# A change to a kernel

A Trainium2 kernel in raw Bass. Each change is traced through the code before it is run; then its result is given, and at the end why.

## The inputs

From the reference program:

~~~python
D_MODEL = 1024
BATCH = 1
SEQ = 256
DEPTH = 1
F32 = jnp.float32
RMS_EPS = 1e-6
N_ATTN_HEADS = 8
ATTN_HEAD_DIM = 64
ATTN_W = N_ATTN_HEADS * ATTN_HEAD_DIM
IDX_HEADS = 16
IDX_DIM = 32
IDX_Q = IDX_HEADS * IDX_DIM
TOPK_MAX = 256
Q_BLOCK = 64
N_BUCKETS = 32
MAX_DISTANCE = 128
RWKV_HEADS = 8
RWKV_HEAD = 64
RWKV_W = RWKV_HEADS * RWKV_HEAD
DECAY_LORA = 64
ICLR_LORA = 64
GATE_LORA = 128
RWKV_IN = 3 * RWKV_W + DECAY_LORA + ICLR_LORA + GATE_LORA
GN_EPS = 64e-5
RWKV_START = 3 * ATTN_W + IDX_Q + IDX_DIM + IDX_HEADS
N_IN = RWKV_START + RWKV_IN + 2 * D_MODEL
IN_SPLITS = (ATTN_W, 2 * ATTN_W, 3 * ATTN_W, 3 * ATTN_W + IDX_Q,
             3 * ATTN_W + IDX_Q + IDX_DIM, RWKV_START,
             RWKV_START + RWKV_IN, RWKV_START + RWKV_IN + D_MODEL)
RWKV_SPLITS = (RWKV_W, 2 * RWKV_W, 3 * RWKV_W, 3 * RWKV_W + DECAY_LORA,
               3 * RWKV_W + DECAY_LORA + ICLR_LORA)
N_EXPERTS = 64
N_GROUPS = 8
TOPK_GROUPS = 4
MOE_TOPK = 8
EXPERT_FF = 256
def setup_inputs(seed=0):
    out = dict(first_inputs(seed))
    for name, value in second_inputs(seed + 1).items():
        if name != "x":
            out[name + "_2"] = value
    return out
def setup_inputs(seed=0):
    import zlib
    import numpy as np
    out = dict(_drawn_inputs(seed))
    spreads = {}
    factors = {'k_k': 5.738,
     'k_a': 5.149,
     'lnx_g': 5.054,
     'lnx_b': 5.701,
     'ev_norm_2': 2.919,
     'diff_lq1_2': 8.0,
     'diff_subln_2': 5.138,
     'mla_g_cq_2': 8.0,
     'mla_g_ckv_2': 8.0,
     'od_norm_2': 6.136,
     'xa_norm_2': 8.0,
     'xa_mem_norm_2': 8.0,
     'final_norm_2': 2.819}
    for name, (base, spread) in spreads.items():
        noise = np.random.default_rng([zlib.crc32(name.encode()), seed]).standard_normal(out[name].shape)
        drawn = base * np.exp(spread * noise) if base else spread * noise
        out[name] = jnp.asarray(drawn.astype(out[name].dtype))
    for name, factor in factors.items():
        out[name] = (out[name] * factor).astype(out[name].dtype)
    return out
~~~

## The kernel

This version passes the check below. Parts that the changes do not touch are left out, as marked.

~~~python
import math
from contextlib import ExitStack
import numpy as np
import concourse.bass as bass
from concourse import mybir
F32 = mybir.dt.float32
FR = mybir.dt.float32r
I32 = mybir.dt.int32
ACT = mybir.ActivationFunctionType
ALU = mybir.AluOpType
AX = mybir.AxisListType
P = 128
S = 256
TT = S // P
D = 1024
DC = D // P
DH = 64
QH = 8
# ... lines 19 to 21 left out
C = 64
NC = S // C
NE = 64
FF = 256
EC = FF // P
CAP = 64
FIXED, WIDE, WHOLE, TWINS, UNITS = 4, 4, 28, 16, 46
NOVF = UNITS // 2
NBLK = FIXED + WIDE + WHOLE + TWINS + NOVF
GRP = 8
LEAD = GRP - FIXED
# ... lines 33 to 35 left out
BIG = 1.0e30
TAKEN = -3.0e38
DECAY = math.exp(-0.5)
# ... lines 39 to 44 stand in the diff
_at = 0
for _name, _rows in COLS:
    COL[_name] = _at
# ... lines 48 to 68 left out
BLOCKS = block_order()
# ... lines 70 to 75 left out
def first_rows():
    rows, n = [], 0
    for kind, i in BLOCKS:
# ... lines 79 to 106 left out
    for n, (kind, i) in enumerate(BLOCKS):
        for half in range(2):
# ... lines 109 to 134 left out
class Stage:
    def __init__(self, nc, name):
        self.nc, self.name = nc, name
        self.ctx = ExitStack()
# ... lines 139 to 148 left out
        for sem in self.sems:
# ... lines 150 to 152 left out
    def sbuf(self, name, shape, dtype=F32):
        return self.ctx.enter_context(self.nc.sbuf_tensor(f"{self.name}_{name}", shape, dtype))
    def sem(self, name):
        sem = self.ctx.enter_context(self.nc.semaphore(f"{self.name}_{name}"))
        self.sems.append(sem)
        return sem
    def block(self):
        return self.nc.Block()
class Chain:
    def __init__(self, eng, sem):
        self.eng, self.sem, self.n = eng, sem, 0
    def step(self, ins):
        self.n += 1
        ins.then_inc(self.sem, 1)
        self.eng.wait_ge(self.sem, self.n)
        return ins
class Weights:
    def __init__(self, nc, ctx):
        self.slots = ctx.enter_context(nc.sbuf_tensor("weight_ring", [P, RING, SLOT], F32))
        self.landed = [ctx.enter_context(nc.semaphore(f"weights_landed_{i}")) for i in range(RING)]
        self.filled = ctx.enter_context(nc.semaphore("banks_filled"))
        self.n_filled = 0
        self.done_at = {}
        self.items = []
        self.index = {}
        self.issued = 0
        self.chosen = self.chosen_ready = None
        self.chosen_seen = False
        self.held = self.expert = None
    def plan(self, stage, key, source, chunks, cols):
        self.index[key] = len(self.items)
        self.items.append((stage, source, chunks, cols))
    def view(self, key):
        n = self.index[key]
        _, _, chunks, cols = self.items[n]
# ... lines 188 to 191 left out
    def load(self, sp, n):
        _, source, chunks, cols = self.items[n]
        if n >= RING:
            sp.wait_ge(self.filled, self.done_at[n - RING])
        dst = self.slots[:, n % RING, 0:chunks * cols].rearrange("p (c n) -> p c n", c=chunks)
# ... lines 197 to 208 left out
class Hybrid:
    def __init__(self, nc, dram, out):
        self.nc, self.dram, self.out = nc, dram, out
        self.ctx = ExitStack()
        self.layer, self.scan, self.mixing, self.shifts = ExitStack(), ExitStack(), ExitStack(), ExitStack()
        self.psum = self.ctx.enter_context(nc.psum_tensor("psum", [P, 8, 512], F32))
        self.w = Weights(nc, self.ctx)
        self.fetched = [self.ctx.enter_context(nc.semaphore(f"rows_{i}_fetched")) for i in range(8)]
# ... lines 217 to 220 left out
    def plan_weights(self):
        d, w = self.dram, self.w
        def wide(stage, name, src, rows_by_chunk, c0, ncols, step=None):
            rows = src.shape[0]
            nk = rows // P
            step = step or SLOT // nk
            how = "(c p) n -> p c n" if rows_by_chunk else "(p c) n -> p c n"
            for i in range(0, ncols, step):
                n = min(step, ncols - i)
                w.plan(stage, (name, i // step), src.rearrange(how, p=P)[:, :, c0 + i:c0 + i + n], nk, n)
        z = d["w_in"][0]
        ada = d["ada_w"][0].rearrange("(p c) n -> p c n", p=P)
# ... lines 233 to 243 stand in the diff
        wide("z", "w_v", z, False, W_V, 512)
        wide("z", "w_iq", z, False, W_IQ, 512)
        wide("dsa", "w_ga", z, False, W_GA, D)
# ... lines 247 to 251 left out
        wide("moe", "sh_gate", d["sh_gate"][0], False, 0, FF)
        wide("moe", "sh_up", d["sh_up"][0], False, 0, FF)
        wide("moe", "sh_down", d["sh_down"][0], True, 0, D)
        def expert(s, h, name, how, chunks, cols):
            kind, i = BLOCKS[s]
# ... lines 257 to 284 left out
        for i in range(2):
            stage = f"layer{i}"
# ... lines 287 to 294 left out
    def weight_loads(self, block, name):
# ... lines 296 to 299 left out
        done = set(names[:names.index(name) + 1]) if name in names else self.finished
# ... lines 301 to 313 left out
    def products(self, name, units):
# ... lines 315 to 326 left out
        with Stage(nc, name) as st:
            filled, base = w.filled, w.n_filled
            drained = {"act": st.sem("drained_by_act"), "dve": st.sem("drained_by_dve")}
            steps = {"act": st.sem("act_steps"), "dve": st.sem("dve_steps")}
            n = {"act": 0, "dve": 0}
            done = {}
# ... lines 333 to 345 left out
            def halves(t, item):
                _, _, chunks, cols = w.items[w.index[items[item]]]
# ... lines 348 to 364 left out
            with nc.Block() as block:
# ... lines 366 to 388 left out
                def drains(eng, who):
                    chain = Chain(eng, steps[who])
                    upto = splits(eng, who)
                    if first_split < len(items):
                        for i, (a, b) in enumerate(parts):
                            if who == "act":
                                nc.scalar.activation(oh[:, a:b], operand[:, a:b], ACT.Copy).then_inc(op_high, 1)
# ... lines 396 to 400 left out
                    for i, u in enumerate(units):
                        upto(u["item"] + 1)
                        if u["engine"] == who:
                            eng.wait_ge(filled, base + i + 1)
                            if u["order"] > 1:
                                eng.wait_ge(drained[who], u["order"] - 1)
                            u["drain"](eng, self.psum[:, i % BANKS, :], chain).then_inc(drained[who], 1)
# ... lines 408 to 413 left out
    def start(self):
        nc, d, w, ps = self.nc, self.dram, self.w, self.psum
# ... lines 416 to 418 left out
        self.ident = K("identity", [P, P])
# ... lines 420 to 423 left out
        self.rwT = K("rwkv_out", [P, 4, S], self.mixing)
        self.blockones = K("head_block_ones", [P, P], self.mixing)
# ... lines 426 to 429 left out
        self.levels = K("level_masks", [P, 6, C], self.scan, "right")
        self.pair = K("pair_masks", [P, 2, C], self.scan, "right")
        self.restart = K("chunk_restart", [P, S], self.scan, "right")
# ... lines 433 to 438 stand in the diff
            c1, gain = st.sbuf("c_silu", [P, DC]), st.sbuf("gain", [P, DC])
            stat, sq = st.sbuf("stat", [P, 8]), st.sbuf("square", [P, TT, D])
            diag, factor = st.sbuf("diagonal", [P, TT, P]), st.sbuf("factor", [P, S])
            m4, cols = st.sbuf("modulation_rows", [P, 512]), st.sbuf("modulation_columns", [P, 2, DC])
            (c_landed, ident_landed, x_landed, gain_landed, bias_landed, strict_landed, rows_landed) = (st.sem(x) for x in (
                "c_landed", "identity_landed", "x_landed", "gain_landed", "bias_landed", "strict_landed", "rows_landed"))
            (silu, repeated, x_turned, rows_turned, rows_copied, half_sum, summed, rooted, diag_made, spread, m4_made, cols_turned, cols_made,
             steps, normed, act_done) = (st.sem(x) for x in (
                 "silu_done", "c_repeated", "x_turned", "rows_turned", "rows_copied", "half_summed", "summed", "rooted", "diagonal_made",
                 "factors_spread", "modulation_rows_made", "columns_turned", "columns_made", "dve_steps", "normed", "features_by_act"))
# ... lines 449 to 459 left out
            base = w.n_filled
# ... lines 461 to 463 left out
            with nc.Block() as block:
                self.weight_loads(block, "mod1")
                @block.scalar
                def _(act):
                    act.dma_start(c1[:], d["c"][0].rearrange("(p c) -> p c", p=P)).then_inc(c_landed, 16)
                    act.dma_start(self.ident[:], d["c_ident"]).then_inc(ident_landed, 16)
                    for t in range(TT):
                        act.dma_start(self.x[:, t, :], d["x"][0, t * P:(t + 1) * P, :]).then_inc(x_landed, 16)
                    act.dma_start(self.brow[:], d["ada_b"][0].rearrange("(j n) -> j n", n=512)).then_inc(bias_landed, 16)
# ... lines 473 to 477 left out
                    nc.scalar.activation(sq[:, 1, :], self.x[:, 1, :], ACT.Square, accum_out=stat[:, 1:2]).then_inc(half_sum, 1)
# ... lines 479 to 481 left out
                    nc.scalar.activation(stat[:, 2:4], stat[:, 0:2], ACT.Sqrt).then_inc(rooted, 1)
                    for name, n in COLS:
                        src = d[name]
                        src = src[0] if name != "r_k" else src[0].rearrange("h e -> (h e)")
                        act.dma_start(rows[COL[name]:COL[name] + n, :], src.rearrange("(r p) -> r p", p=P)).then_inc(rows_landed, 16)
# ... lines 487 to 490 left out
                    for c in range(4, DC):
                        nc.scalar.activation(self.hT[:, c, :], self.hT[:, c, :], ACT.Identity, bias=cols[:, 0, c:c + 1],
                                             scale=cols[:, 1, c:c + 1]).then_inc(act_done, 1)
                    act.wait_ge(act_done, 4)
                @block.tensor
                def _(pe):
                    pe.wait_ge(ident_landed, 16)
                    pe.wait_ge(x_landed, 16 * TT)
                    for c in range(DC):
                        for t in range(TT):
                            o = (c % 2) * S + t * P
                            mm = nc.tensor.transpose(ps[:, c // 2, o:o + P], self.x[:, t, bass.DynSlice(c, P, DC)], self.ident[:, :])
# ... lines 503 to 505 left out
                    for k in range(DC):
                        self.matvec(pe, ("mod1", k), 4, k)
                        if k == 4:
                            pe.wait_ge(diag_made, TT)
                            pe.wait_ge(strict_landed, 16)
# ... lines 511 to 523 stand in the diff
                @block.vector
                def _(dve):
                    v, ch = nc.vector, Chain(dve, steps)
                    dve.wait_ge(ident_landed, 16)
                    v.tensor_copy(self.pick[:], self.ident[0:12, 0:12].unsqueeze(2).to_broadcast([12, 12, 32])).then_inc(repeated, 1)
                    dve.wait_ge(silu, 1)
                    v.tensor_copy(self.c32[:], c1[:].unsqueeze(2).to_broadcast([P, DC, 32])).then_inc(repeated, 1)
                    dve.wait_ge(x_landed, 16 * TT)
                    ch.step(v.tensor_tensor_reduce(out=sq[:, 0, :], in0=self.x[:, 0, :], in1=self.x[:, 0, :], scale=1.0, scalar=0.0,
# ... lines 533 to 536 left out
                    self.inverse_root(dve, ch, rooted, 1, stat[:, 0:2], stat[:, 2:4], stat[:, 4:6])
                    for t in range(TT):
                        v.tensor_scalar(diag[:, t, :], self.ident[:], stat[:, 2 + t:3 + t], None, ALU.mult).then_inc(diag_made, 1)
                    dve.wait_ge(spread, 1)
                    ch.step(v.tensor_copy(factor[:], ps[:, 5, 0:S]))
                    dve.wait_ge(x_turned, 1)
                    for b in range(4):
                        v.tensor_tensor(self.hT[:, 2 * b:2 * b + 2, :], ps[:, b, :].rearrange("p (c s) -> p c s", c=2),
                                        factor[:].unsqueeze(1).to_broadcast([P, 2, S]), ALU.mult).then_inc(normed, 1)
                    dve.wait_ge(normed, 4)
                    dve.wait_ge(w.filled, base + DC)
# ... lines 548 to 554 stand in the diff
                    for c in range(4):
                        ch.step(v.tensor_scalar(self.hT[:, c, :], self.hT[:, c, :], cols[:, 1, c:c + 1], cols[:, 0, c:c + 1],
                                                ALU.mult, ALU.add))
                    dve.wait_ge(rows_turned, 1)
                    v.tensor_copy(self.col[:], ps[:, 7, 0:NCOL]).then_inc(rows_copied, 1)
                    dve.wait_ge(rows_copied, 1)
    def matvec(self, pe, key, bank, k):
# ... lines 562 to 575 stand in the diff
        return self.col[p0:p1, at:at + 1]
    def count_unit(self, j, layer=0):
        w = self.w
        w.n_filled += 1
        w.done_at[w.index[(("xa_wkv", layer), j)]] = w.n_filled
        return w.n_filled
    def norm(self, name, x, dst, gain_dram, modulate=None, out_dram=None, tokens=None, normed=None, also=None):
        nc = self.nc
        with Stage(nc, name) as st:
            g = st.sbuf("gain", [P, D])
            y = st.sbuf("normed", [P, TT, D]) if normed is None else normed
            done = tokens if tokens is not None else y
            stat = st.sbuf("stat", [P, 8])
            landed, stored = st.sem("gain_landed"), st.sem("stored")
            half_sum, summed, rooted, ready, turned = (st.sem(s) for s in ("half_summed", "summed", "rooted", "ready", "turned"))
            drained, steps = {"act": st.sem("drained_by_act"), "dve": st.sem("drained_by_dve")}, st.sem("dve_steps")
            with nc.Block() as block:
                self.weight_loads(block, name)
                def drain(eng, who, copy):
                    for b in range(0 if who == "dve" else 1, 4, 2):
                        eng.wait_ge(turned, b + 1)
                        copy(dst[:, 2 * b:2 * b + 2, :],
                             self.psum[:, b, :].rearrange("p (c s) -> p c s", c=2)).then_inc(drained[who], 1)
                    eng.wait_ge(drained[who], 2)
                @block.scalar
                def _(act):
                    act.dma_start(g[:], gain_dram.partition_broadcast(P)).then_inc(landed, 16)
# ... lines 603 to 607 left out
                    nc.scalar.activation(stat[:, 2:4], stat[:, 0:2], ACT.Sqrt).then_inc(rooted, 1)
                    if out_dram is not None:
                        for t in range(TT):
                            act.wait_ge(ready, t + 1)
                            act.dma_start(out_dram[:, t, :], y[:, t, :]).then_inc(stored, 16)
                        act.wait_ge(stored, 16 * TT)
                    if dst is not None:
                        drain(act, "act", lambda out, src: nc.scalar.activation(out, src, ACT.Copy))
# ... lines 616 to 651 left out
    def hold(self, bank, n):
        for _ in range(n):
            self.nc.tensor.matmul(self.psum[:, bank, 0:S], self.ident[:, :], self.strict[:, 0, :], start=True, stop=True)
    def norm_twice(self, loads, early):
        nc, ps, d = self.nc, self.psum, self.dram
        x, dst = self.x, self.hT
        with Stage(nc, "ev_norm") as st:
            g, gc, ge = st.sbuf("gain", [P, D]), st.sbuf("gain_columns", [P, DC]), st.sbuf("even_gain_columns", [P, DC])
            y, sq, stat = st.sbuf("gained", [P, TT, D]), st.sbuf("square", [P, D]), st.sbuf("stat", [P, 16])
# ... lines 661 to 733 left out
    def to_features(self, key, item_chunks, actT, nk, m0, dst, engine, first=True, last=True, func=None, cols=P):
# ... lines 735 to 745 left out
    def to_tokens(self, key, actT, nk, c0, ncols, dst, engine, first=True, last=True):
# ... lines 747 to 771 left out
        for nm, dst in (("w_q", self.qT), ("w_k", self.kT)):
# ... lines 773 to 779 left out
    def rwkv(self):
        nc = self.nc
        with ExitStack() as keep:
            def T(name, shape):
                return keep.enter_context(nc.sbuf_tensor("rw_" + name, shape, F32))
            SC = [P, 4, S]
            gate, bonus, A, R, V, yT = (T(n, SC) for n in ("gate", "bonus", "A", "R", "V", "yT"))
# ... lines 787 to 795 left out
    def rwkv_prepare(self, gate, bonus, A, B, K, R, V, t1, pend):
        nc, col, w, ps = self.nc, self.column, self.w, self.psum
        SC = [P, 4, S]
        N = len(ZR_ORDER)
        with Stage(nc, "rwprep") as st:
# ... lines 801 to 804 left out
            iclr, pp, pprev = bonus, cum, decay
            stay, keep_k = st.sbuf("one_less_mu", [P, 14]), st.sbuf("one_less_k_a", [P, 4])
            (op_high, op_low, high_made, low_made, scaled, shifted, steps, columns_made, inputs_made, lora_filled, norm_filled,
             bonus_filled, decay_made, iclr_made, k_factor_made, squares_made, norms_made, cum_made, before_made, powers_made,
             products_made, rows_copied) = (st.sem(x) for x in (
                 "operand_high_made", "operand_low_made", "weights_high_made", "weights_low_made", "units_scaled", "units_shifted",
                 "dve_steps", "columns_made", "lora_inputs_made", "lora_filled", "norms_filled", "bonus_filled", "decay_made",
# ... lines 812 to 823 stand in the diff
            def halves(buf, t):
                return buf[:, t % 2, :].rearrange("p (c n) -> p c n", c=DC)
            def two(bank):
                return ps[:, bank, :].rearrange("p (c s) -> p c s", c=2)
            def quarter(b0, c):
                return ps[:, b0 + c // 2, (c % 2) * S:(c % 2 + 1) * S]
            with nc.Block() as block:
                self.weight_loads(block, "mod2")
                @block.tensor
                def _(pe):
                    def unit(t):
                        if t >= 3:
                            pe.wait_ge(shifted, t - 2)
                        if t == 0:
                            w.arrived(pe, ("w_zr", ZR_ORDER[0]))
                            wv = w.view(("w_zr", ZR_ORDER[0]))
# ... lines 840 to 846 left out
                        for j in range(2):
                            for k in range(DC):
                                for i, (a, b) in enumerate(ways):
# ... lines 850 to 855 left out
                                                  small[lo:hi, chunk, :], start=True, stop=True)
                        mm.then_inc(lora_filled, 1)
                    def head_sums(b0, sem):
# ... lines 859 to 885 stand in the diff
                    def high(t):
                        w.arrived(act, ("w_zr", ZR_ORDER[t]))
                        if t >= 3:
                            act.wait_ge(w.filled, done[t - 2])
                        a.activation(halves(wh, t), w.view(("w_zr", ZR_ORDER[t])), ACT.Copy).then_inc(high_made, 1)
                    def scale(t):
                        act.wait_ge(w.filled, done[t])
                        for j in range(2):
                            c = 2 * ZR_ORDER[t] + j
                            last = a.activation(dst[ZR_ORDER[t]][:, j, :], ps[:, t % 3, j * S:(j + 1) * S], ACT.Copy,
                                                scale=stay[:, c:c + 1])
                        last.then_inc(scaled, 1)
                    for lo, hi in parts:
                        a.activation(oh[:, lo:hi], self.hT[:, lo:hi], ACT.Copy).then_inc(op_high, 1)
# ... lines 900 to 933 left out
                    for b in range(2):
                        last = a.activation(t1[:, 2 * b:2 * b + 2, :], two(5 + b), ACT.Sqrt)
# ... lines 936 to 940 left out
                    act.wait_ge(before_made, 1)
                    act.wait_ge(powers_made, 1)
                    a.activation(pp[:], cum[:], ACT.Exp, scale=-DECAY).then_inc(powers_made, 1)
# ... lines 944 to 950 stand in the diff
                def _(dve):
                    v, ch = nc.vector, Chain(dve, steps)
                    def low(t):
                        dve.wait_ge(high_made, t)
                        v.tensor_tensor(halves(wl, t), w.view(("w_zr", ZR_ORDER[t])), halves(wh, t).bitcast(F32),
                                        ALU.subtract).then_inc(low_made, 1)
                    def shift(t):
                        dve.wait_ge(scaled, t + 1)
                        for j in range(2):
                            c = 2 * ZR_ORDER[t] + j
# ... lines 961 to 1019 left out
    def rwkv_chunks(self, head, B, K, V, BK, pend, gate, bonus, yT):
        nc = self.nc
        W = QH * DH
        with Stage(nc, "rwchunk") as st:
# ... lines 1024 to 1028 left out
            filled, act_done, steps = st.sem("filled"), st.sem("act_done"), st.sem("dve_steps")
# ... lines 1030 to 1098 left out
            with ExitStack() as scope, nc.Block() as block:
# ... lines 1100 to 1102 left out
                def product(b, a, x, sem):
                    for h in range(QH):
                        for lo in (0, C):
                            rows = slice(lo, lo + C)
# ... lines 1107 to 1109 left out
                def _(pe):
                    for q in range(2):
                        pe.wait_ge(xt_made, q + 1)
                        for h in range(QH):
                            for lo in (0, C):
                                rows = slice(lo, lo + C)
# ... lines 1116 to 1171 left out
            with Stage(nc, "rwseq") as s2:
# ... lines 1173 to 1175 left out
                with nc.Block() as block:
                    self.weight_loads(block, "rwseq")
                    @block.tensor
                    def _(pe):
# ... lines 1180 to 1205 left out
                        for n in range(NC):
# ... lines 1207 to 1214 left out
                            for h in range(QH):
                                mm = nc.tensor.matmul(out(n, 3, h), S_(h), head(3, h, t0, t1_), start=False, stop=False,
                                                      skip_group_check=True)
# ... lines 1218 to 1238 left out
                    def _(dve):
                        v = nc.vector
                        v.memset(state[:], 0.0).then_inc(dve_d, 1)
                        for n in range(NC):
# ... lines 1243 to 1251 left out
                            v.tensor_tensor(sv, sv, pend[:, :, n:n + 1].to_broadcast([P, 4, DH]), ALU.mult).then_inc(dve_d, 1)
                        dve.wait_ge(dve_d, 4 * NC + 1)
                    @block.scalar
                    def _(act):
                        for n in range(NC):
                            act.wait_ge(pe_done, 4 * n + 4)
                            nc.scalar.activation(yT[:, :, n * C:(n + 1) * C], by_head(ps[:, 6 + n % 2, 0:256]),
                                                 ACT.Copy).then_inc(act_d, 1)
                        act.wait_ge(act_d, NC)
        self.scan.close()
# ... lines 1262 to 1342 stand in the diff
        with Stage(nc, name) as st:
            logit = st.sbuf("logits", [P, 2, ns * TT, S])
            prob = st.sbuf("probs", [P, 2, ns * TT, S])
            pT = st.sbuf("probs_T", [P, 2, TT, S])
            nmax, rsum, rinv = (st.sbuf(x, [P, 2, ns * TT]) for x in ("neg_max", "row_sum", "row_inv"))
            scored, maxed, exped, normed, turned, copied, valued, stored = (st.sem(x) for x in (
                "scored", "maxed", "exped", "normed", "turned", "copied", "valued", "stored"))
            steps = st.sem("dve_steps")
            with nc.Block() as block:
                self.weight_loads(block, name)
                @block.tensor
                def _(pe):
                    for i in range(-1, n + 2):
# ... lines 1356 to 1363 left out
                        if 1 <= i <= n:
# ... lines 1365 to 1367 left out
                            else:
                                if i >= 4:
                                    pe.wait_ge(stored, i - 3)
# ... lines 1371 to 1379 left out
                        if i >= 2:
                            u = i - 2
                            pe.wait_ge(copied, u + 1)
                            if u >= 2:
                                pe.wait_ge(stored, u - 1)
# ... lines 1385 to 1443 left out
    def sparse_attention(self):
        nc, ps = self.nc, self.psum
        L = lambda n, s: self.keep(n, s, self.mixing)
        self.attnT = L("attn_out", [P, 4, S])
        rows = nc.dram_tensor("bias_rows", [QH, 2 * S], F32).ap()
        with Stage(nc, "dsa_keep") as keep:
            bias = keep.sbuf("bias", [P, QH, TT, S])
            with Stage(nc, "dsa") as st:
# ... lines 1452 to 1455 left out
                brow = st.sbuf("bias_row", [QH, 2 * S])
                vals, vout, stored, landed = st.sem("bias_values"), st.sem("bias_out"), st.sem("stored"), st.sem("landed")
                dots, drained, steps = st.sem("dots"), st.sem("drained"), st.sem("steps")
                w, gates = self.w, [("w_ga", i, self.ga) for i in range(4)] + [("w_gr", i, self.gr) for i in range(4)]
                base = w.n_filled
# ... lines 1461 to 1464 left out
                with nc.Block() as block:
                    self.weight_loads(block, "dsa")
                    @block.tensor
                    def _(pe):
# ... lines 1469 to 1481 left out
                        for g, (name, i, _) in enumerate(gates):
                            pe.wait_ge(drained, 8 + g + 1)
                            w.arrived(pe, (name, i))
                            wv = w.view((name, i))
# ... lines 1486 to 1491 left out
                    def _(act):
                        act.wait_ge(vout, 1)
                        act.dma_start(rows, brow[:]).then_inc(stored, 16)
                        act.wait_ge(stored, 16)
                        for h in range(QH):
                            src = bass.AP(tensor=rows.tensor, offset=h * 2 * S, ap=[[1, P], [P, TT], [1, S]])
                            act.dma_start(shifted[:, h], src).then_inc(landed, 16)
                        act.wait_ge(landed, 16 * QH)
                        for g, (_, i, dst) in enumerate(gates):
                            act.wait_ge(w.filled, base + g + 1)
                            nc.scalar.activation(dst[:, 2 * i:2 * i + 2, :], ps[:, g, :].rearrange("p (c s) -> p c s", c=2),
                                                 ACT.Sigmoid).then_inc(gated, 1)
                        act.wait_ge(gated, len(gates))
# ... lines 1505 to 1510 stand in the diff
                        for t in range(TT):
                            for b in range(8):
# ... lines 1513 to 1515 left out
                                w = self.iw[:, t, h0:h0 + 5:4].unsqueeze(2).to_broadcast([P, 2, S])
# ... lines 1517 to 1545 left out
    def mix_and_project(self):
        nc = self.nc
        units = []
        with Stage(nc, "mixtmp") as st:
            tmp = st.sbuf("tmp", [P, 512])
            for src, gate, key in ((self.attnT, self.ga, "w_attn_br"), (self.rwT, self.gr, "w_rwkv_br")):
                for i in range(2):
                    for j in range(2):
                        m = 4 * i + 2 * j
                        def drain(eng, bank, chain, m=m, gate=gate, key=key):
# ... lines 1556 to 1566 left out
    def residual(self, name, key, srcT, nk, c0, gate=None):
# ... lines 1568 to 1584 left out
    def moe(self):
        nc, ps, w, d = self.nc, self.psum, self.w, self.dram
# ... lines 1587 to 1590 left out
        with Stage(nc, "moe") as st:
# ... lines 1592 to 1605 left out
            NGRP, COLS = group(NBLK - 1) + 1, 2 * NBLK
            pos, posT = st.sbuf("place", [P, TT, NE]), st.sbuf("place_T", [NE, S])
            tab = [table[:, j * COLS:(j + 1) * COLS] for j in range(3)] + [table[:, 3 * COLS:]]
            order, cols, over = st.sbuf("order_key", [NE, NE]), st.sbuf("expert_columns", [NE, 12]), st.sbuf("over", [NE, NE])
# ... lines 1610 to 1614 left out
            chosen = st.sbuf("chosen_experts", [1, 2 * COLS], I32)
# ... lines 1616 to 1627 left out
            rows = nc.dram_tensor("expert_rows", [NBLK * CAP, D], F32).ap()
# ... lines 1629 to 1643 left out
            stored = [st.sem(f"block_out_{i}_stored") for i in range(3)]
            fetched = self.fetched
            w.chosen, w.chosen_ready = chosen, chosen_made
            base = w.n_filled
# ... lines 1648 to 1658 left out
            for s in range(NBLK):
                kind, last = BLOCKS[s][0], s + 1 if BLOCKS[s][0] == "wide" else s
# ... lines 1661 to 1682 left out
            def weights_of(name, s, h):
                kind = BLOCKS[s][0]
# ... lines 1685 to 1704 left out
            with nc.Block() as block:
                self.weight_loads(block, "moe")
                @block.tensor
                def _(pe):
                    for j, name in enumerate(("sh_gate", "sh_up")):
                        w.arrived(pe, (name, 0))
                        wv = w.view((name, 0))
# ... lines 1712 to 1727 left out
                    wv = w.view(("sh_down", 0))
# ... lines 1729 to 1734 left out
                    def gather(g, c):
                        n, c0 = DC * g + c, LEAD * CAP if g == 0 else 0
# ... lines 1737 to 2125 left out
    def memory_unit(self, pe, j, bank, layer=0):
        nc, w, ps = self.nc, self.w, self.psum
        key = (("xa_wkv", layer), j)
        w.arrived(pe, key)
        wv = w.view(key)
# ... lines 2131 to 2139 left out
        dst = self.mkT[:, 2 * j:2 * j + 2, :] if j < 4 else self.mv[:, :, (j - 4) * 256:(j - 3) * 256]
# ... lines 2141 to 2152 left out
    def unit(self, key, groups, dst, src_view, engine, first=True, last=True, scale=None, func=None):
# ... lines 2154 to 2162 left out
        lo, hi = slice(0, 32), slice(32, 64)
# ... lines 2164 to 2179 left out
        nc, ps, d = self.nc, self.psum, self.dram
# ... lines 2181 to 2386 left out
        nc, ps = self.nc, self.psum
# ... lines 2388 to 2501 left out
        nc, ps, w, d = self.nc, self.psum, self.w, self.dram
        last, NG, scale = i == 1, 16, 256 ** -0.5
# ... lines 2504 to 2509 left out
        base = w.n_filled
        for t, key in enumerate(keys):
            w.done_at[w.index[key]] = base + t + 1
        w.n_filled = base + len(keys)
# ... lines 2514 to 2522 left out
        N = S + TT
        two = lambda bank: bank.rearrange("p (c s) -> p c s", c=2)
# ... lines 2525 to 3010 left out
~~~

## The check

Each version is built for the chip and then run in the instruction-level simulator with its race detector on. The run must end, and the outputs must be finite and agree with the reference within bounds. A version can fail by a data race, a semaphore race, a deadlock, NaN or inf, wrong values, a read of memory that it has not written, or a refusal by the build. The simulator fills memory that was never written with NaN and refuses most reads of bytes that still belong to an earlier tile.

## Change 1, to the kernel above

~~~diff
--- before.py
+++ after.py
@@ -39,6 +39,8 @@
 W_Q, W_K, W_V, W_IQ, W_IK, W_IW = 0, 512, 1024, 1536, 2048, 2080
 W_ZR, W_GA, W_GR = 2096, 3888, 4912
 ZR_ORDER = (6, 2, 3, 0, 1, 4, 5)
+PREP_ORDER = (("zr", 0), ("zr", 1), ("mod", 0), ("zr", 2), ("mod", 1), ("zr", 3), ("mod", 2), ("mod", 3), ("zr", 4),
+              ("mod", 4), ("zr", 5), ("mod", 5), ("mod", 6), ("zr", 6), ("mod", 7))
 COLS = (("tshift_mu", 14), ("decay_w0", 4), ("iclr_a0", 4), ("k_k", 4), ("k_a", 4), ("r_k", 4),
         ("lnx_g", 4), ("lnx_b", 4), ("diff_subln_2", 1), ("mla_g_cq_2", 2), ("mla_g_ckv_2", 1))
 COL = {}
@@ -233,11 +235,17 @@
         for k in range(DC):
             w.plan("mod1", ("mod1", k), ada[:, k:k + 1, 0:2 * D], 1, 2 * D)
         zr = z.rearrange("(p c) n -> p c n", p=P)
-        for i in ZR_ORDER:
-            w.plan("zr", ("w_zr", i), zr[:, :, W_ZR + i * FF:W_ZR + (i + 1) * FF], DC, FF)
-        for k in range(2 * DC):
+        def modulation(stage, k):
             c0 = 2 * D * (1 + k // DC)
-            w.plan("mod2" if k < DC else "rwnorm", ("mod2", k), ada[:, k % DC:k % DC + 1, c0:c0 + 2 * D], 1, 2 * D)
+            w.plan(stage, ("mod2", k), ada[:, k % DC:k % DC + 1, c0:c0 + 2 * D], 1, 2 * D)
+        for kind, n in PREP_ORDER:
+            if kind == "zr":
+                c0 = W_ZR + ZR_ORDER[n] * FF
+                w.plan("mod2", ("w_zr", ZR_ORDER[n]), zr[:, :, c0:c0 + FF], DC, FF)
+            else:
+                modulation("mod2", n)
+        for k in range(DC, 2 * DC):
+            modulation("rwnorm", k)
         wide("z", "w_ikw", z, False, W_IK, 48)
         wide("z", "w_q", z, False, W_Q, 512)
         wide("z", "w_k", z, False, W_K, 512)
@@ -433,6 +441,7 @@
         self.c32 = K("c_repeated", [P, DC, 32], self.mixing)
         self.brow = K("modulation_bias", [12, 512], self.mixing)
         self.pick = K("bias_choice", [12, 12, 32], self.mixing)
+        self.mod_landed = self.ctx.enter_context(nc.semaphore("modulation_landed"))
         self.later_landed = self.ctx.enter_context(nc.semaphore("later_constants_landed"))
         with Stage(nc, "start") as st:
             rows = st.sbuf("param_rows", [NCOL, P])
@@ -511,13 +520,10 @@
                             nc.tensor.matmul(ps[:, 5, 0:S], ones, diag[:].rearrange("p t q -> p (t q)"), start=True,
                                              stop=True).then_inc(spread, 1)
                     pe.wait_ge(m4_made, 1)
-                    for v in range(2):
+                    for c in range(DC):
                         for half in range(2):
-                            j = 2 * v + half
-                            for c in range(DC):
-                                mm = nc.tensor.matmul(ps[half * DH:(half + 1) * DH, 6, v * DC + c:v * DC + c + 1],
-                                                      m4[:, bass.DynSlice(c, DH, DC)], self.ident[:, 32 * j:32 * j + 1],
-                                                      start=True, stop=True)
+                            mm = nc.tensor.matmul(ps[half * DH:(half + 1) * DH, 6, 4 * c:4 * c + 4],
+                                                  m4[:, bass.DynSlice(c, DH, DC)], self.ident[:, 0:P:32], start=True, stop=True)
                     mm.then_inc(cols_turned, 1)
                     pe.wait_ge(rows_landed, 16 * len(COLS))
                     nc.tensor.transpose(ps[:, 7, 0:NCOL], rows[:, :], self.ident[0:NCOL, 0:NCOL]).then_inc(rows_turned, 1)
@@ -548,7 +554,10 @@
                     v.tensor_copy(m4[:], ps[:, 4, :]).then_inc(m4_made, 1)
                     dve.wait_ge(gain_landed, 16)
                     dve.wait_ge(cols_turned, 1)
-                    ch.step(v.tensor_copy(cols[:].rearrange("p v c -> p (v c)"), ps[:, 6, 0:2 * DC]))
+                    for half in range(2):
+                        lo = half * DH
+                        ch.step(v.tensor_copy(cols[lo:lo + DH].rearrange("p v c -> p c v"),
+                                              ps[lo:lo + DH, 6, 0:4 * DC].rearrange("p (c v h) -> p c v h", c=DC, h=2)[:, :, :, half]))
                     v.scalar_tensor_tensor(out=cols[:, 1, :], in0=cols[:, 1, :], scalar=1.0, in1=gain[:], op0=ALU.add,
                                            op1=ALU.mult).then_inc(cols_made, 1)
                     dve.wait_ge(cols_made, 1)
@@ -562,14 +571,14 @@
         nc, w = self.nc, self.w
         w.arrived(pe, key)
         wv = w.view(key)
-        for j in range(4):
-            mm = nc.tensor.matmul(self.psum[32 * j:32 * j + 32, bank, :], self.c32[:, k, :], wv[:, 0, j * 512:(j + 1) * 512],
-                                  start=(k == 0), stop=False, skip_group_check=True)
-        if k == DC - 1:
+        if k % DC == 0:
             part = 0 if key[0] == "mod1" else 1 + key[1] // DC
             for j in range(4):
-                mm = nc.tensor.matmul(self.psum[32 * j:32 * j + 32, bank, :], self.pick[:, 4 * part + j, :], self.brow[:, :],
-                                      start=False, stop=True, skip_group_check=True)
+                nc.tensor.matmul(self.psum[32 * j:32 * j + 32, bank, :], self.pick[:, 4 * part + j, :], self.brow[:, :],
+                                 start=True, stop=False, skip_group_check=True)
+        for j in range(4):
+            mm = nc.tensor.matmul(self.psum[32 * j:32 * j + 32, bank, :], self.c32[:, k % DC, :], wv[:, 0, j * 512:(j + 1) * 512],
+                                  start=False, stop=(k % DC == DC - 1), skip_group_check=True)
         mm.then_inc(w.filled, 1)
     def column(self, name, i=0, p0=0, p1=P):
         at = COL[name] + i
@@ -812,12 +821,10 @@
                  "iclr_made", "k_factor_made", "squares_made", "norms_made", "cum_made", "before_made", "powers_made",
                  "bonus_products_made", "modulation_rows_copied"))
             base = w.n_filled
-            done = [base + t + 1 for t in range(N)]
-            for t, i in enumerate(ZR_ORDER):
-                w.done_at[w.index[("w_zr", i)]] = done[t]
-            for k in range(DC):
-                w.done_at[w.index[("mod2", k)]] = base + N + k + 1
-            w.n_filled = base + N + DC
+            done = [base + PREP_ORDER.index(("zr", t)) + 1 for t in range(N)]
+            for n, (kind, i) in enumerate(PREP_ORDER):
+                w.done_at[w.index[("w_zr", ZR_ORDER[i]) if kind == "zr" else ("mod2", i)]] = base + n + 1
+            w.n_filled = base + len(PREP_ORDER)
             dst = {6: small[:, 0:2, :], 2: kr[:, 0:2, :], 3: kr[:, 2:4, :], 0: R[:, 0:2, :], 1: R[:, 2:4, :],
                    4: V[:, 0:2, :], 5: V[:, 2:4, :]}
             parts = [(0, DC // 2), (DC // 2, DC)]
@@ -859,27 +866,34 @@
                         for c in range(4):
                             mm = nc.tensor.matmul(quarter(b0, c), self.blockones[:, :], t1[:, c, :], start=True, stop=True)
                         mm.then_inc(sem, 1)
+                    def modulation(*ks):
+                        for k in ks:
+                            self.matvec(pe, ("mod2", k), 7, k)
                     unit(0)
                     unit(1)
                     pe.wait_ge(self.later_landed, 16 * self.n_later)
                     pe.wait_ge(inputs_made, 2)
                     lora(0, DH, 0, 0, 3)
+                    modulation(0)
                     unit(2)
                     lora(DH, P, 512, 0, 5)
+                    modulation(1)
                     pe.wait_ge(decay_made, 1)
                     lora(0, P, 1024, 1, 3)
                     unit(3)
+                    modulation(2, 3)
                     pe.wait_ge(iclr_made, 1)
                     pe.wait_ge(squares_made, 1)
                     head_sums(5, norm_filled)
                     unit(4)
+                    modulation(4)
                     unit(5)
+                    modulation(5, 6)
                     unit(6)
+                    modulation(7)
                     pe.wait_ge(products_made, 1)
                     pe.wait_ge(k_factor_made, 2)
                     head_sums(3, bonus_filled)
-                    for k in range(DC):
-                        self.matvec(pe, ("mod2", k), 7, k)
                 @block.scalar
                 def _(act):
                     a = nc.scalar
@@ -944,7 +958,7 @@
                     a.activation(pprev[:], decay[:], ACT.Exp, scale=-DECAY).then_inc(powers_made, 1)
                     scale(5)
                     scale(6)
-                    act.wait_ge(w.filled, base + N + DC)
+                    act.wait_ge(w.filled, base + len(PREP_ORDER))
                     a.activation(self.mod_rows[:, 0, :], ps[:, 7, :], ACT.Copy).then_inc(rows_copied, 1)
                     act.wait_ge(rows_copied, 1)
                 @block.vector
@@ -1262,81 +1276,93 @@
         self.g2 = self.keep("gate_2", [P, D], self.layer, "right")
         self.mod = self.keep("modulation_2", [P, 3 * D], self.shifts, "right")
         with Stage(nc, "rwgn") as s2:
-            mean, sq = s2.sbuf("mean", [P, 4, S]), s2.sbuf("sq", [P, 4, S])
-            choose = s2.sbuf("row_choice", [P, 4, P])
-            chosen, widened, kept = s2.sem("choice_made"), s2.sem("rows_widened"), s2.sem("rows_kept")
+            sq, rest = s2.sbuf("sq", [P, 4, S]), s2.sbuf("rest", [P, 4, S])
+            warm = s2.sbuf("warm", [P, 1])
+            root, spread = s2.sbuf("root", [P, S]), s2.sbuf("head_choice", [P, 2, DH])
+            rows = nc.dram_tensor("modulation_rows", [2, 4, 512], F32).ap()
+            (mean_filled, var_filled, spread_filled, squared, chosen, var_made, rooted, inverted, steps, stored) = (
+                s2.sem(x) for x in ("means_filled", "variances_filled", "inverse_spread", "squared", "choice_made", "variance_made",
+                                    "rooted", "inverted", "dve_steps", "rows_stored"))
             ps, w = self.psum, self.w
             row_copied, base = s2.sem("second_row_copied"), w.n_filled
             for k in range(DC):
                 w.done_at[w.index[("mod2", DC + k)]] = base + k + 1
             w.n_filled = base + DC
+            def two(bank):
+                return ps[:, bank, :].rearrange("p (c s) -> p c s", c=2)
             with nc.Block() as block:
                 self.weight_loads(block, "rwnorm")
-                pe2, dve2, act2, st2 = s2.sem("pe2"), s2.sem("dve2"), s2.sem("act2"), s2.sem("steps2")
                 @block.tensor
                 def _(pe):
                     for c in range(4):
                         mm = nc.tensor.matmul(ps[:, c // 2, (c % 2) * S:(c % 2 + 1) * S], self.blockones[:, :], yT[:, c, :],
                                               start=True, stop=True)
-                    mm.then_inc(pe2, 1)
-                    def widen(i):
-                        if i >= 4:
-                            pe.wait_ge(kept, i - 3)
-                        nc.tensor.matmul(ps[:, 4 + i % 4, :], choose[:, i % 4, :], self.mod_rows[:, i // 4, :], start=True,
-                                         stop=True).then_inc(widened, 1)
-                    pe.wait_ge(chosen, 1)
-                    for i in range(4):
-                        widen(i)
-                    pe.wait_ge(dve2, 1)
+                    mm.then_inc(mean_filled, 1)
+                    self.hold(5, 4)
+                    pe.wait_ge(squared, 1)
                     for c in range(4):
-                        mm = nc.tensor.matmul(ps[:, 2 + c // 2, (c % 2) * S:(c % 2 + 1) * S], self.blockones[:, :], sq[:, c, :],
+                        mm = nc.tensor.matmul(ps[32 * c:32 * c + 32, 2, 0:S], self.blockones[:, 0:P:4], sq[:, c, :],
                                               start=True, stop=True)
-                    mm.then_inc(pe2, 1)
-                    for k in range(DC):
-                        self.matvec(pe, ("mod2", DC + k), 0, k)
-                    pe.wait_ge(row_copied, 1)
-                    for i in range(4, 8):
-                        widen(i)
+                    mm.then_inc(var_filled, 1)
+                    for k in range(3):
+                        self.matvec(pe, ("mod2", DC + k), 3, DC + k)
+                    pe.wait_ge(chosen, 4)
+                    pe.wait_ge(inverted, 1)
+                    for c in range(4):
+                        lo = 32 * c
+                        mm = nc.tensor.matmul(ps[:, c // 2, (c % 2) * S:(c % 2 + 1) * S],
+                                              spread[lo:lo + 32].rearrange("p u m -> p (u m)"), root[lo:lo + 32, :],
+                                              start=True, stop=True)
+                    mm.then_inc(spread_filled, 1)
+                    for k in range(3, DC):
+                        self.matvec(pe, ("mod2", DC + k), 3, DC + k)
                 @block.vector
                 def _(dve):
-                    v, ch = nc.vector, Chain(dve, st2)
-                    dve.wait_ge(pe2, 1)
+                    v, ch = nc.vector, Chain(dve, steps)
+                    dve.wait_ge(mean_filled, 1)
                     for b in range(2):
-                        ch.step(v.scalar_tensor_tensor(out=yT[:, 2 * b:2 * b + 2, :].rearrange("p c s -> p (c s)"),
-                                                       in0=ps[:, b, :], scalar=-1.0 / DH,
-                                                       in1=yT[:, 2 * b:2 * b + 2, :].rearrange("p c s -> p (c s)"),
-                                                       op0=ALU.mult, op1=ALU.add))
-                    v.tensor_tensor(sq[:], yT[:], yT[:], ALU.mult).then_inc(dve2, 1)
-                    dve.wait_ge(pe2, 2)
-                    for b in range(2):
-                        last = v.tensor_scalar(mean[:, 2 * b:2 * b + 2, :].rearrange("p c s -> p (c s)"), ps[:, 2 + b, :],
-                                               1.0 / DH, 64e-5, ALU.mult, ALU.add)
-                        ch.step(last) if b == 0 else last.then_inc(dve2, 1)
-                    dve.wait_ge(act2, 1)
-                    ch.step(v.reciprocal(mean[:], mean[:]))
-                    ch.step(v.tensor_tensor(yT[:], yT[:], mean[:], ALU.mult))
+                        last = v.scalar_tensor_tensor(out=yT[:, 2 * b:2 * b + 2, :], in0=two(b), scalar=-1.0 / DH,
+                                                      in1=yT[:, 2 * b:2 * b + 2, :], op0=ALU.mult, op1=ALU.add)
+                    ch.step(last)
+                    v.tensor_tensor(sq[:], yT[:], yT[:], ALU.mult).then_inc(squared, 1)
+                    dve.wait_ge(squared, 1)
+                    ch.step(v.tensor_tensor(yT[:], yT[:], gate[:], ALU.mult))
+                    dve.wait_ge(var_filled, 1)
+                    v.tensor_scalar(root[:], ps[:, 2, 0:S], 1.0 / DH, 64e-5, ALU.mult, ALU.add).then_inc(var_made, 1)
+                    for c in range(2):
+                        v.scalar_tensor_tensor(out=rest[:, c, :], in0=bonus[:, c, :], scalar=self.column("lnx_b", c), in1=gate[:, c, :],
+                                               op0=ALU.add, op1=ALU.mult).then_inc(steps, 1)
+                    dve.wait_ge(rooted, 1)
+                    v.reciprocal(root[:], root[:]).then_inc(inverted, 1)
+                    for c in range(2, 4):
+                        v.scalar_tensor_tensor(out=rest[:, c, :], in0=bonus[:, c, :], scalar=self.column("lnx_b", c), in1=gate[:, c, :],
+                                               op0=ALU.add, op1=ALU.mult).then_inc(steps, 1)
+                    dve.wait_ge(spread_filled, 1)
                     for c in range(4):
-                        ch.step(v.tensor_scalar(yT[:, c, :], yT[:, c, :], self.column("lnx_g", c), self.column("lnx_b", c),
-                                                ALU.mult, ALU.add))
-                    ch.step(v.tensor_tensor(yT[:], yT[:], bonus[:], ALU.add))
-                    ch.step(v.tensor_tensor(self.rwT[:], yT[:], gate[:], ALU.mult))
+                        v.scalar_tensor_tensor(out=yT[:, c, :], in0=yT[:, c, :], scalar=self.column("lnx_g", c),
+                                               in1=ps[:, c // 2, (c % 2) * S:(c % 2 + 1) * S], op0=ALU.mult,
+                                               op1=ALU.mult).then_inc(steps, 1)
+                    dve.wait_ge(steps, ch.n + 8)
+                    v.tensor_tensor(self.rwT[:], yT[:], rest[:], ALU.add).then_inc(steps, 1)
+                    dve.wait_ge(steps, ch.n + 9)
                 @block.scalar
                 def _(act):
-                    nc.scalar.activation(choose[:], self.ident[:, 0:P:32].unsqueeze(2).to_broadcast([P, 4, P]),
-                                         ACT.Copy).then_inc(chosen, 1)
-                    def keep_row(i):
-                        act.wait_ge(widened, i + 1)
-                        dst = self.mod[:, i * 512:(i + 1) * 512] if i < 6 else self.g2[:, (i - 6) * 512:(i - 5) * 512]
-                        nc.scalar.activation(dst, ps[:, 4 + i % 4, :], ACT.Copy).then_inc(kept, 1)
-                    for i in range(4):
-                        keep_row(i)
-                    act.wait_ge(dve2, 2)
-                    nc.scalar.activation(mean[:], mean[:], ACT.Sqrt).then_inc(act2, 1)
+                    act.dma_start(rows[0], self.mod_rows[0:P:32, 0, :]).then_inc(stored, 16)
+                    nc.scalar.activation(warm[:], self.ident[:, 0:1], ACT.Sqrt)
+                    for c in range(4):
+                        lo = 32 * c
+                        nc.scalar.activation(spread[lo:lo + 32], self.ident[lo:lo + 32, lo:lo + 32:16].unsqueeze(2).to_broadcast([32, 2, DH]),
+                                             ACT.Copy).then_inc(chosen, 1)
+                    act.wait_ge(var_made, 1)
+                    nc.scalar.activation(root[:], root[:], ACT.Sqrt).then_inc(rooted, 1)
                     act.wait_ge(w.filled, base + DC)
-                    nc.scalar.activation(self.mod_rows[:, 1, :], ps[:, 0, :], ACT.Copy).then_inc(row_copied, 1)
-                    for i in range(4, 8):
-                        keep_row(i)
-                    act.wait_ge(kept, 8)
+                    nc.scalar.activation(self.mod_rows[:, 1, :], ps[:, 3, :], ACT.Copy).then_inc(row_copied, 1)
+                    act.wait_ge(row_copied, 1)
+                    act.dma_start(rows[1], self.mod_rows[0:P:32, 1, :]).then_inc(stored, 16)
+                    act.wait_ge(stored, 32)
+                    flat = rows.rearrange("a j n -> (a j n)")
+                    act.dma_start(self.mod[:], flat[0:3 * D].partition_broadcast(P)).then_inc(self.mod_landed, 16)
+                    act.dma_start(self.g2[:], flat[3 * D:4 * D].partition_broadcast(P)).then_inc(self.mod_landed, 16)
     def attend(self, name, units, scale, ns=1, neg_lam=None):
         nc, ps = self.nc, self.psum
         n = len(units)
@@ -1505,6 +1531,7 @@
                     @block.vector
                     def _(dve):
                         v, ch = nc.vector, Chain(dve, steps)
+                        dve.wait_ge(self.mod_landed, 32)
                         dve.wait_ge(vals, 1)
                         v.tensor_copy(brow[:], ps[0:QH, 0, :]).then_inc(vout, 1)
                         ch.step(v.tensor_scalar(msk[:], self.causal[:], -1.0, BIG, ALU.add, ALU.mult))
~~~

### Trace

1. The hunks in order.
- `PREP_ORDER`: 15 items, 7 `zr` and 8 `mod`, interleaved.
- `plan_weights`: ring order follows `PREP_ORDER`, all under stage "mod2"; items 8..15 stay in "rwnorm".
- `start`: new semaphore `mod_landed`.
- `start` PE: 16 matmuls with N=4 into `ps[.., 6, 4c:4c+4]`.
- `start` DVE: two strided copies from bank 6 into `cols`.
- `matvec`: the bias matmuls come first with `start=True`, the weight matmuls follow with `start=False`.
- `rwkv_prepare`: `done`, `done_at`, `n_filled` taken from `PREP_ORDER`; `modulation` on bank 7 interleaved; ACT wait value.
- `rwgn`: rewritten. New `rest`, `warm`, `root`, `spread`, DRAM `rows`; banks 0, 1, 2, 3, 5; new semaphores.
- `dsa` DVE: waits `mod_landed` at 32.

2. Does the `filled` count match the PE order in `rwkv_prepare`? The PE issues unit0, unit1, mod0, unit2, mod1, unit3, mod2, mod3, unit4, mod4, unit5, mod5, mod6, unit6, mod7. That is `PREP_ORDER` item for item. `done` = base + (1, 2, 4, 6, 9, 11, 14), and the final count is base+15, equal to the old N+DC = 7+8. Bank 7 is untouched by units (banks 0..2), `lora` and `head_sums` (banks 3..6). The ACT copy of bank 7 waits for base+15, the increment of mod7. The counts agree.

3. Can the ring stall? ACT `high(t)` needs item t landed and, for t≥3, `done[t-2]`. The longest distance between consecutive `zr` items is 3 positions (5 to 8, 10 to 13). `RING`, the ACT order of `high` and the line of `weight_loads` that lists stage names are left out, so this is not decided here.

4. Is the new column turn right? `m4` partition group j (32j..) holds chunk j of 512 values. `out[i, 4c+j] = m4[32j, c+8i]`, for both halves. The old code put j = 2v+half at column v·8+c for that half. The new copy reads column 4c+2v+h with h = half and writes `cols[p, v, c]`. For c=7, v=1, half=1 the column is 31, the last written. Nothing accumulates, so repeated `start=True` clears only bits. Input and output start at the same partition `lo`. Values are unchanged.

5. Is `matvec` still a sound group? For k%8 = 0 four K=12 matmuls open quadrants 0..3 with `start=True`; each clears its own quadrant only. The weight matmuls then add, and k%8 = 7 stops. For `rwgn`, k = 8..15 gives `part` = 1 + 8//8 = 2, `pick[:, 8+j]`, inside 12, and `c32[:, k % DC]`. `brow` is now read at k=0 of "mod1" instead of k=7. The PE wait on `bias_landed` is not among the printed lines (503 to 505 are left out), so its position is unknown.

6. `rwgn` statistics. Means fill banks 0, 1 (`mean_filled`); DVE waits, centres `yT` with two disjoint writes, `ch.step` on the last (steps=1). `sq` is written, `squared`=1, DVE waits on it before overwriting `yT` with `yT*gate` (steps=2, `ch.n`=2). The PE waits `squared`, then writes `ps[32c:32c+32, 2, 0:S]` with `blockones[:, 0:P:4]`: columns 0..60 (16 of them) are head 0, columns 64..124 head 1. All 128 partitions of bank 2 are written before `var_filled`. `hold(5, 4)` writes bank 5, which nothing in this stage reads.

7. The `root` chain: `var_made` → ACT Sqrt → `rooted` → DVE reciprocal → `inverted` → PE. Each link has its wait. `spread[lo+r, u, m] = ident[lo+r, lo+16u]`, so the product picks row lo for output partitions 0..63 and row lo+16 for 64..127. `chosen` reaches 4 before the PE reads it. Algebra: `yc*gate*g*inv + (bonus+b)*gate` equals the old `(yc*inv*g + b + bonus)*gate`.

8. DVE counts on `steps`: 2 from the chain, 4 from `rest`, 4 from the scaling, total 10 = `ch.n + 8`; the add makes 11 = `ch.n + 9`. The overwrite of banks 0, 1 by the PE waits `inverted`, which follows the steps=1 wait on the DVE reads of those banks. That write-after-read is closed. The DVE reads banks 0, 1 after `spread_filled` while the PE writes bank 3, a different bank.

9. Do the four spread matmuls collide with each other? Their operands are `spread[lo:lo + 32]` and `root[lo:lo + 32, :]`, K=32, starting at partitions 0, 32, 64, 96, so each is a different row tile. The outputs:
- c=0: row tile 0, bank 0, columns 0:256, all 128 partitions.
- c=1: row tile 32, bank 0, columns 256:512, all 128 partitions.
- c=2: row tile 64, bank 1, columns 0:256.
- c=3: row tile 96, bank 1, columns 256:512.
No wait stands between them; only the last carries `then_inc(spread_filled, 1)`. The Trainium skill, "TensorE: Matmul & The Clock Gate", states that small-K matmuls sliced at distinct row groups run concurrently, a few nanoseconds apart. The Trainium skill, "PSUM — Partial Sum Buffer", states that different row tiles may not access one bank at once, that software must synchronise them, and that two such writes of one tiling mode into one bank and quadrant raise the collision error whatever the columns. Program order on the PE does not separate them. This is a bank conflict.

10. DRAM path. `act.dma_start(rows[0], self.mod_rows[0:P:32, 0, :])` reads what the earlier stage copied and waited for (`rows_copied`). `rows[1]` follows the `row_copied` wait. `stored` at 32 needs both DMAs fully landed, and both broadcasts come after it. `mod` takes flat 0:3072, `g2` 3072:4096, matching the old chunks 0..5 and 6..7. The source steps 32 partitions in dim 0; the single-row step rule is stated for compute engines, and for a DMA the Trainium skill does not say.

11. `mod_landed` receives 16+16 and the `dsa` DVE waits for 32, the full sum. The semaphore lives on `self.ctx`, outside the stage. The readers of `mod` and `g2` are left out. `warm` is written once and never read. Space: `rest` replaces `mean` at 4 KiB, `root` 1 KiB plus `spread` 512 B replace `choose` 2 KiB, so no growth.

12. Weighing. Counts, indices and algebra close on printed lines. The ring depth, the `bias_landed` wait and the strided DMA source rest on unseen lines and give no verdict. The one fault that the printed lines show is step 9: two row tiles writing one bank with nothing between them, present in the instruction stream on every schedule once `rwgn` is reached. The forecast is a failure there, as a PSUM bank conflict.

Verdict before the run: it fails with a data race (chance of passing: 30 in 100).

### Result

The version failed with a data race.

~~~text
PsumBankConflict: PSUM bank conflict (core 0): PE WRITE(psum) and the earlier PE WRITE(psum) both use PSUM bank 0, partitions 0-31, and nothing orders them: the earlier instruction is PE instruction #1355 and engine PE is only synchronized with PE instructions through #1338. PSUM collision: two Tensor Engine matmuls from different row tiles (stationary operands at SBUF partitions 0 and 32, tiling mode 32x128) write the same PSUM bank quadrant (partitions 0-127 and 0-127) without ordering. The PE array runs different row tiles of one tiling mode concurrently; on trn2 this is NRT error 1004 (PSUM_COLLISION) at 4 or more fp32 columns per matmul and silently wrong sums at 1-2 columns.
Prior Instruction I-2208 :  PE Matmult wait:S[rwgn_inverted]>=1 out=[dt.float32@psum_set:[[4096, 128], [1, 256]]] in=[dt.float32@rwgn_root_set:[[256, 32], [1, 256]], dt.float32@rwgn_head_choice_set:[[128, 32], [1, 128]]] start_tensor_calc=True stop_tensor_calc=True tile_size=(32, 128) tile_position=(0, 0) 
Current Instruction I-2209 :  PE Matmult out=[dt.float32@psum_set+256:[[4096, 128], [1, 256]]] in=[dt.float32@rwgn_root_set+8192:[[256, 32], [1, 256]], dt.float32@rwgn_head_choice_set+4096:[[128, 32], [1, 128]]] start_tensor_calc=True stop_tensor_calc=True tile_size=(32, 128) tile_position=(32, 0) 
~~~

## Trying a fix

Step 9 found it: I-2208 and I-2209 are its c=0 and c=1, at tile positions (0, 0) and (32, 0), both in bank 0. PE is synchronized only through #1338. Each row tile needs its own bank; banks 4 to 7 are available, and c=2 with c=3 needs the same cure.

~~~diff
--- before.py
+++ after.py
@@ -1311,5 +1311,5 @@
                     for c in range(4):
                         lo = 32 * c
-                        mm = nc.tensor.matmul(ps[:, c // 2, (c % 2) * S:(c % 2 + 1) * S],
+                        mm = nc.tensor.matmul(ps[:, 4 + c, 0:S],
                                               spread[lo:lo + 32].rearrange("p u m -> p (u m)"), root[lo:lo + 32, :],
                                               start=True, stop=True)
@@ -1341,5 +1341,5 @@
                     for c in range(4):
                         v.scalar_tensor_tensor(out=yT[:, c, :], in0=yT[:, c, :], scalar=self.column("lnx_g", c),
-                                               in1=ps[:, c // 2, (c % 2) * S:(c % 2 + 1) * S], op0=ALU.mult,
+                                               in1=ps[:, 4 + c, 0:S], op0=ALU.mult,
                                                op1=ALU.mult).then_inc(steps, 1)
                     dve.wait_ge(steps, ch.n + 8)
~~~

The four row tiles write banks 4, 5, 6 and 7, and the DVE reads the same banks after `spread_filled`. `hold(5, 4)` precedes `var_filled`, hence `inverted`; the accumulation in bank 3 is untouched. No semaphore count or SBUF size changes. The former `rwgn` also wrote banks 4 to 7. What remains is a fault hidden later, such as the broadcasts into `mod` and `g2`, whose readers are left out, so a pass is likely. Chance of passing: 84 in 100.

The patched version passed the check.

The run confirms that giving c=0 to c=3 banks 4 to 7 removes the conflict; the patched version was not run on a chip. The patch cures the fault, adds no wait and keeps the four row tiles free to overlap, at the cost of four banks for the spread products in place of two. The bank 1 pair was never run alone. "Each row tile needs its own bank" is too strong: a wait between the two writes would also serve.

## Why change 1 failed

The rule comes from the PSUM page named in step 9: different row tiles must not access one bank at once, and software must order them. By that page a chip is harmed too: error 1004 at 4 or more fp32 columns per matmul, and these write 256. Before the change, the matmuls of `rwgn` on `self.blockones[:, :]` and `choose[:, i % 4, :]` spanned all 128 rows, so no two of them came from different row tiles.

The trace in hindsight. Step 9 decided it, though its words "whatever the columns" go past the page, which gives the error at 4 or more fp32 columns per matmul and silently wrong sums at 1-2. Step 10's remark on the DMA source leaves out that the rule that partitions come from dim 0 is given for DMAs too, and `self.mod_rows[0:P:32, 0, :]` steps them there. Step 12 also puts that source among the points that rest on unseen lines, though its line is printed. Steps 3 and 5 and the readers of `mod` and `g2` in step 11 rested on left-out lines and were left open. The patched version differs from the failing one only in the banks and columns of the spread matmuls and of the DVE read, so the ring depth, the `bias_landed` wait and that DMA source pass the check; that settles nothing about the chip.

To carry over. When a change adds matmuls whose operands are sliced at different 32-partition starts, list the output bank and quadrants of each. The vendor's rule on that page asks for separate banks, or a wait or an explicit drain between different row tiles, and the measured error is for row tiles of one tiling mode in one bank and quadrant; disjoint columns are not enough.
